# A change to a kernel

A Trainium2 kernel in raw Bass. Each change is traced through the code before it is run; then its result is given, and at the end why.

## The inputs

From the reference program:

~~~python
D_MODEL = 2048
BATCH = 1
SEQ = 256
DEPTH = 1
MLA_HEADS = 8
MLA_Q_RANK = 512
MLA_KV_RANK = 256
MLA_NOPE = 128
MLA_ROPE = 64
MLA_V = 128
ROPE_THETA = 10000.0
Q_BLOCK = 128
GLA_HEADS = 4
GLA_DK = D_MODEL // 2 // GLA_HEADS
GLA_DV = D_MODEL // GLA_HEADS
GLA_GATE_RANK = 16
GLA_TAU = 16.0
GLA_CHUNK = 64
D_FF = 5632
CONV_WIDTH = 3
EPS = 1e-6
IN_SIZES = (MLA_Q_RANK, MLA_KV_RANK, MLA_ROPE,
            GLA_HEADS * GLA_DK, GLA_HEADS * GLA_DK, GLA_HEADS * GLA_DV,
            GLA_GATE_RANK, GLA_HEADS * GLA_DV,
            D_MODEL, D_MODEL)
IN_OFFSETS = tuple(int(v) for v in np.cumsum(IN_SIZES)[:-1])
D_IN = int(sum(IN_SIZES))
kernel_name = 'hybrid_mla_gla_convffn_block'
_drawn_inputs = setup_inputs
def setup_inputs(seed: int = 0) -> dict:
    key = jax.random.key(seed)
    ks = jax.random.split(key, 24)
    def dense(k, shape):
        return jax.random.normal(k, (DEPTH,) + shape, jnp.float32) * (shape[0] ** -0.5)
    def gain(k, n):
        return 1.0 + 0.02 * jax.random.normal(k, (DEPTH, n), jnp.float32)
    def bias(k, n):
        return 0.01 * jax.random.normal(k, (DEPTH, n), jnp.float32)
    return {
        'x': jax.random.normal(ks[0], (BATCH, SEQ, D_MODEL), jnp.float32),
        'c': jax.random.normal(ks[1], (BATCH, D_MODEL), jnp.float32),
        'positions': jnp.broadcast_to(jnp.arange(SEQ, dtype=jnp.int32), (BATCH, SEQ)),
        'w_ada': dense(ks[2], (D_MODEL, 6 * D_MODEL)),
        'b_ada': bias(ks[3], 6 * D_MODEL),
        'g_pre_mix': gain(ks[4], D_MODEL),
        'w_in': dense(ks[5], (D_MODEL, D_IN)),
        'g_q_lat': gain(ks[6], MLA_Q_RANK),
        'w_q_up': dense(ks[7], (MLA_Q_RANK, MLA_HEADS * (MLA_NOPE + MLA_ROPE))),
        'g_kv_lat': gain(ks[8], MLA_KV_RANK),
        'w_kv_up': dense(ks[9], (MLA_KV_RANK, MLA_HEADS * (MLA_NOPE + MLA_V))),
        'w_gla_gate_up': dense(ks[10], (GLA_GATE_RANK, GLA_HEADS * GLA_DK)),
        'b_gla_gate': bias(ks[11], GLA_HEADS * GLA_DK),
        'g_gla_out': gain(ks[12], GLA_DV),
        'w_branch_a': dense(ks[13], (MLA_HEADS * MLA_V, D_MODEL)),
        'w_branch_b': dense(ks[14], (GLA_HEADS * GLA_DV, D_MODEL)),
        'w_mix_out': dense(ks[15], (D_MODEL, D_MODEL)),
        'g_post_mix': gain(ks[16], D_MODEL),
        'g_pre_ffn': gain(ks[17], D_MODEL),
        'w_ffn_up': dense(ks[18], (D_MODEL, 2 * D_FF)),
        'conv_w': jax.random.normal(ks[19], (DEPTH, CONV_WIDTH, 2 * D_FF), jnp.float32) * (CONV_WIDTH ** -0.5),
        'conv_b': bias(ks[20], 2 * D_FF),
        'w_ffn_down': dense(ks[21], (D_FF, D_MODEL)),
        'g_post_ffn': gain(ks[22], D_MODEL),
    }
def setup_inputs(seed=0):
    import zlib
    import numpy as np
    out = dict(_drawn_inputs(seed))
    spreads = {}
    factors = {'g_q_lat': 8.0,
     'g_kv_lat': 8.0,
     'b_gla_gate': 8.0,
     'g_gla_out': 27.17,
     'g_post_mix': 5.118,
     'g_pre_ffn': 13.495,
     'conv_b': 31.135,
     'g_post_ffn': 22.482}
    for name, (base, spread) in spreads.items():
        noise = np.random.default_rng([zlib.crc32(name.encode()), seed]).standard_normal(out[name].shape)
        drawn = base * np.exp(spread * noise) if base else spread * noise
        out[name] = __import__('jax').numpy.asarray(drawn.astype(out[name].dtype))
    for name, factor in factors.items():
        out[name] = (out[name] * factor).astype(out[name].dtype)
    return out
~~~

## The kernel

This version passes the check below. Parts that the changes do not touch are left out, as marked.

~~~python
from contextlib import ExitStack
import numpy as np
import concourse.bass as bass
from concourse import mybir
P = 128
F32 = mybir.dt.float32
F32R = mybir.dt.float32r
I32 = mybir.dt.int32
U8 = mybir.dt.uint8
ALU = mybir.AluOpType
ACT = mybir.ActivationFunctionType
AX = mybir.AxisListType.X
D = 2048
S = 256
NT = S // P
H = 8
NOPE, ROPE, VD = 128, 64, 128
QR, KVR = 512, 256
GH = 4
DK, DV = D // 2 // GH, D // GH
GR = 16
TAU = 16.0
FF = 5632
KT = D // P
EPS = 1e-6
THETA = 10000.0
C_Q = 0
C_KV = C_Q + QR
C_KR = C_KV + KVR
C_GQ = C_KR + ROPE
C_GK = C_GQ + GH * DK
C_GV = C_GK + GH * DK
C_LR = C_GV + GH * DV
C_OG = C_LR + GR
C_GA = C_OG + GH * DV
C_GB = C_GA + D
UC = 512
AC = 1024
RING = 4
ADA_BLOCK = D // P * (D // AC)
MLA_SCALE = float(NOPE + ROPE) ** -0.5
GLA_SCALE = float(DK) ** -0.5
LEVELS = 9
V_BADA, V_C, V_GPRE = 0, 96, 112
V_GQ, V_GKV, V_BGLA, V_GOUT, V_GFFN, V_CB = 128, 132, 134, 142, 146, 162
V_CW = 256
V_END = V_CW + 3 * 2 * FF // P
GROUPS = ([("misc", 8, 4), ("qlat", 8, 4)] + [("gq", 8, 4)] * 2
# ... lines 49 to 52 left out
def starts(name):
    u = t = p = 0
    a = 2 * ADA_BLOCK
    for kind, nu, nt in GROUPS:
        if kind == name:
            return u, t, p, a
        u, t, p = u + nu, t + nt, p + nu // 2 - 1
        if nu in (4, 8) and a < 6 * ADA_BLOCK:
            a += nu // 2
    return u, t, p, a
UNITS = starts("end")[0]
FIRST_OF = {g[0]: starts(g[0]) for g in GROUPS}
def level_masks():
    j, i = np.arange(P)[:, None], np.arange(P)[None, :]
    out = [i == j]
    for lv in range(1, LEVELS - 1):
        h = 1 << (lv - 1)
        out.append((i // (2 * h) == j // (2 * h)) & (j % (2 * h) < h) & (i % (2 * h) >= h))
    return np.concatenate(out, axis=1).astype(np.int32)
def constants():
    ident = np.eye(P, dtype=np.float32)
    rot = np.zeros((P, P), np.float32)
    for b in (0, ROPE):
        for m in range(ROPE // 2):
            rot[b + m + ROPE // 2, b + m] = -1.0
            rot[b + m, b + m + ROPE // 2] = 1.0
    q, k = np.arange(P)[:, None], np.arange(P)[None, :]
    causal = np.where(k <= q, 0.0, -1e30).astype(np.float32)
    inv = 1.0 / (np.float32(THETA) ** (np.arange(0, ROPE, 2, dtype=np.float32) / np.float32(ROPE)))
    inv = np.tile(inv.astype(np.float32), 4)[:, None]
    return np.ascontiguousarray(np.concatenate([ident, rot, causal, inv], axis=1))
def build(nc, ap, out):
# ... lines 85 to 88 left out
    with ctx:
        def sb(name, shape, dt):
            return ctx.enter_context(nc.sbuf_tensor(name, shape, dt))
        def sem(name):
            return ctx.enter_context(nc.semaphore(name))
# ... lines 94 to 100 left out
        ones = sb("ones", [P, P], F32)
        masks = sb("masks", [P, LEVELS - 1, P], U8)
        cos_t = sb("cos_t", [P, S], F32)
        sin_t = sb("sin_t", [P, S], F32)
# ... lines 105 to 112 left out
        def at(kb, name, shape, dt, size_kb):
            words = 1
            for n in shape[1:]:
                words *= n
            assert words * 4 <= size_kb * 1024 and (kb + size_kb) * 1024 <= cap_kb, name
            with nc.sbuf_tensor(name + "_before", [P, max(kb, 0) * 256 + 8], F32):
                with nc.sbuf_tensor(name, shape, dt) as t:
                    pass
            return t
# ... lines 122 to 126 left out
        B = 16
# ... lines 128 to 144 left out
        red = at(B + 37, "red", [P, 2, S], F32, 2)
        masks_i = at(B + 39, "masks_i", [P, LEVELS - 1, P], I32, 4)
        acc_2 = at(B + 128, "acc_2", [P, D], F32, 8)
        lat = at(B + 48, "lat", [P, 6, S], F32, 6)
# ... lines 149 to 163 left out
        w_gate = at(B + 48, "w_gate", [P, GH * DK], F32, 4)
        pre = at(B + 96, "pre", [P, 8, S], F32, 8)
        suf = at(B + 104, "suf", [P, 8, S], F32, 8)
        dec = at(B + 112, "dec", [P, 8, S], F32, 8)
        qk = at(B + 120, "qk", [P, 8, S], F32, 8)
# ... lines 169 to 191 left out
        brow_f = ytmp[:].rearrange("p a t -> p (a t)")
        ps = ctx.enter_context(nc.psum_tensor("ps", [P, 8, UC], F32))
        x_loaded, rows_loaded, const_loaded = sem("x_loaded"), sem("rows_loaded"), sem("const_loaded")
        first_rows_loaded, masks_loaded = sem("first_rows_loaded"), sem("masks_loaded")
        gate_w_loaded, post_loaded, x_again_loaded = sem("gate_w_loaded"), sem("post_loaded"), sem("x_again_loaded")
        post_f_loaded, bias_f_loaded, stored = sem("post_f_loaded"), sem("bias_f_loaded"), sem("stored")
        raw_loaded = [sem(f"raw_loaded{r}") for r in range(RING)]
        ada_loaded = [sem(f"ada_loaded{r}") for r in range(RING)]
        hi_done, lo_done = sem("hi_done"), sem("lo_done")
        pairs_used = sem("pairs_used")
        tile_ready = sem("tile_ready")
        tile_half = sem("tile_half")
        tile_empty = sem("tile_empty")
        ada_used = sem("ada_used")
        acc_zero = sem("acc_zero")
        mod_ready, mod_psum = sem("mod_ready"), sem("mod_psum")
        dve_step, act_step, pool_step = sem("dve_step"), sem("act_step"), sem("pool_step")
        setup_done = sem("setup_done")
        rows_t, vec_ready, c_ready = sem("rows_t"), sem("vec_ready"), sem("c_ready")
        ssq_x, rms_x, norm_x, xt_psum, xt_copied = (sem("ssq_x"), sem("rms_x"), sem("norm_x"), sem("xt_psum"),
                                                    sem("xt_copied"))
        recip_x, attn_zero = sem("recip_x"), sem("attn_zero")
        h_ready, h_hi, h_lo = sem("h_ready"), sem("h_hi"), sem("h_lo")
        angle_ready, table_ready = sem("angle_ready"), sem("table_ready")
        lat_squared, lat_summed, lat_rms, lat_normed, lat_hi, lat_lo = (
            sem("lat_squared"), sem("lat_summed"), sem("lat_rms"), sem("lat_normed"), sem("lat_hi"), sem("lat_lo"))
        rot_ready, rope_done = sem("rot_ready"), sem("rope_done")
        scores_ready, max_ready, exp_done, probs_ready = (sem("scores_ready"), sem("max_ready"), sem("exp_done"),
                                                          sem("probs_ready"))
        pt_ready, pt_copied, ctx_ready, ctx_hi, ctx_lo = (sem("pt_ready"), sem("pt_copied"), sem("ctx_ready"),
                                                          sem("ctx_hi"), sem("ctx_lo"))
        gate_psum, gate_pre, gate_soft, decay_ready = (sem("gate_psum"), sem("gate_pre"), sem("gate_soft"),
                                                       sem("decay_ready"))
        dec_ready, qk_ready, scan_ready, level_ready, level_taken = (
            sem("dec_ready"), sem("qk_ready"), sem("scan_ready"), sem("level_ready"), sem("level_taken"))
        og_psum, og_copied, og_squared, og_summed, og_rms, og_silu, og_gated, og_hi, og_lo = (
            sem("og_psum"), sem("og_copied"), sem("og_squared"), sem("og_summed"), sem("og_rms"), sem("og_silu"),
            sem("og_gated"), sem("og_hi"), sem("og_lo"))
        sig_done, mul_done, merged_ready, merged_hi, merged_lo = (
            sem("sig_done"), sem("mul_done"), sem("merged_ready"), sem("merged_hi"), sem("merged_lo"))
        gate_row, gg_ready = sem("gate_row"), sem("gg_ready")
        rms_y, x1_ready, ssq_1, rms_1, norm_1, x1t_psum, h2_ready, h2_hi, h2_lo = (
            sem("rms_y"), sem("x1_ready"), sem("ssq_1"), sem("rms_1"), sem("norm_1"), sem("x1t_psum"),
# ... lines 235 to 237 left out
        sum_f, rms_f, out_ready = sem("sum_f"), sem("rms_f"), sem("out_ready")
        def halves(t, h):
            v = t[:, :, :].rearrange("p d (b s h) -> p (d b) s h", s=2, h=h)
            return v[:, :, 0, :], v[:, :, 1, :]
        def spread(col, like):
            return col.to_broadcast(list(like.shape))
        class Steps:
            def __init__(self, eng, s):
                self.eng, self.s, self.n = eng, s, 0
            def mark(self, ins):
                ins.then_inc(self.s, 1)
                self.n = self.n + 1
            def wait(self):
                self.eng.wait_ge(self.s, self.n)
        block = ctx.enter_context(nc.Block())
        @block.sync
        def _(sp):
            def load_unit(u, r, src):
                if not isinstance(u, int) or u >= RING:
                    sp.wait_ge(lo_done, u - (RING - 1))
                sp.dma_start(raw[:, r], src).then_inc(raw_loaded[r], 16)
            def load_ada(a, r, src):
                if not isinstance(a, int) or a >= RING:
                    sp.wait_ge(ada_used, a - (RING - 1))
                sp.dma_start(ada[:, r], src).then_inc(ada_loaded[r], 16)
            def two_kt(w, row0, col0):
                return w[bass.ds(row0, 2 * P), bass.ds(col0, UC)].rearrange("(k p) n -> p k n", p=P)
            def ada_src(block_no, kt, half):
                return w_ada[bass.ds(kt * P, P), bass.ds(block_no * D + half * AC, AC)]
            def group(u0, nu, src, a0=None, a_block=None, a_kt=None, slot0=0):
                for j in range(nu):
                    load_unit(u0 + j, (slot0 + j) % RING, src(j))
                    if a0 is not None and j % 2 == 1:
                        n = j // 2
                        load_ada(a0 + n, n % RING, ada_src(a_block, a_kt + n // 2, n % 2))
            def small(dst, src, loaded=rows_loaded):
                sp.dma_start(dst, src).then_inc(loaded, 16)
            def as_rows(v):
                return v.rearrange("(r c) -> r c", c=P)
            def first_ada(half, i):
                for r in range(RING):
                    a = 2 * KT * half + 4 * i + r
                    load_ada(a, r, ada_src(r % 2, 2 * i + r // 2, half))
            def load_misc(j):
                r = j % RING
                rs = w_in[j * 2 * P:(j + 1) * 2 * P, :].rearrange("(k p) n -> p k n", p=P)
                if j >= RING:
                    sp.wait_ge(lo_done, j - (RING - 1))
                sp.dma_start(raw[:, r, :, 0:320], rs[:, :, C_KV:C_KV + 320]).then_inc(raw_loaded[r], 16)
                sp.dma_start(raw[:, r, :, 320:384], rs[:, :, C_KR:C_KR + ROPE]).then_inc(raw_loaded[r], 16)
                sp.dma_start(raw[:, r, :, 384:512], rs[:, :, C_LR:C_LR + P]).then_inc(raw_loaded[r], 16)
# ... lines 289 to 337 left out
            for n in range(4):
# ... lines 339 to 341 left out
                for k in range(2):
                    dst = raw[:, r, k, :].rearrange("p (h e) -> p h e", h=4)
                    sp.dma_start(dst, kvv[:, k, 4 * hh:4 * hh + 4, part * NOPE:part * NOPE + P])\
                        .then_inc(raw_loaded[r], 16)
            s0 = FIRST_OF["gk"][0] % RING
            u0, _, _, a0 = FIRST_OF["gk"]
            with sp.Fori(0, 2) as g:
                group(u0 + 8 * g, 8, lambda j: two_kt(w_in, 256 * j, C_GK + UC * g), a0 + 4 * g, 3, 8 + 2 * g, s0)
            sp.wait_ge(tile_ready, FIRST_OF["gk"][1])
            sp.dma_start(w_gate[0:GR, :], w_gla_gate_up).then_inc(gate_w_loaded, 16)
            u0, _, _, a0 = FIRST_OF["gv"]
            with sp.Fori(0, 2) as g:
                group(u0 + 8 * g, 8, lambda j: two_kt(w_in, 256 * j, C_GV + UC * g), a0 + 4 * g, 3, 12 + 2 * g, s0)
            with sp.Fori(2, 4) as g:
                group(u0 + 8 * g, 8, lambda j: two_kt(w_in, 256 * j, C_GV + UC * g), a0 + 4 * g, 4, 2 * g - 4, s0)
            u0, _, _, a0 = FIRST_OF["og"]
            with sp.Fori(0, 6) as g:
                group(u0 + 8 * g, 8, lambda j: two_kt(w_in, 256 * j, C_OG + UC * g), a0 + 4 * g, 4, 4 + 2 * g, s0)
            with sp.Fori(6, 12) as g:
                group(u0 + 8 * g, 8, lambda j: two_kt(w_in, 256 * j, C_OG + UC * g), a0 + 4 * g, 2, 2 * g - 12, s0)
            sp.wait_ge(og_psum, 8)
            sp.dma_start(gpost_m[:], g_post_mix[0:1, :].to_broadcast([P, D])).then_inc(post_loaded, 16)
            u0, _, _, a0 = FIRST_OF["ba"]
            with sp.Fori(0, 2) as g:
                for n in range(2):
                    group(u0 + 8 * g + 4 * n, 4, lambda j: two_kt(w_branch_a, 256 * j, 2 * UC * g + UC * n),
                          None, None, None, s0)
                    for m in range(2):
                        load_ada(a0 + 4 * g + 2 * n + m, 2 * n + m, ada_src(2, 12 + 2 * g + n, m))
# ... lines 371 to 404 left out
        def _(pe):
            mm = nc.tensor.matmul
            def tile_free(t):
                if not isinstance(t, int) or t >= 4:
                    pe.wait_ge(tile_empty, t - 3)
# ... lines 410 to 430 left out
            def feature_group(u0, t0, nu, moving, slot, kt0=0, moving_ready=None):
                for j in range(0, nu, 2):
                    feature_pair(u0 + j, t0, kt0 + 2 * j, j == nu - 2, moving, (slot + j) % RING, j == 0, moving_ready)
# ... lines 434 to 456 left out
            def mod_columns(n_block, used, bank=4):
                pe.wait_ge(ada_used, used)
                if n_block:
                    pe.wait_ge(mod_ready, n_block)
                for i in range(KT):
                    ins = mm(ps[:, bank, i:i + 1], acc[:, i * P:(i + 1) * P], ones[:, 0:1], start=True, stop=True)
                ins.then_inc(mod_psum, 1)
# ... lines 464 to 528 left out
            def rope_rotate():
                pe.wait_ge(tile_empty, FIRST_OF["kup"][1])
                pe.wait_ge(lat_rms, 1)
                for i in range(4):
                    mm(ps[:, 4 + i // 2, (i % 2) * S:(i % 2 + 1) * S], rot[:], q_rope_in[:, i, :], start=True, stop=True)
                mm(ps[:, 6, 0:S], rot[:], k_rope_in[:], start=True, stop=True).then_inc(rot_ready, 1)
# ... lines 535 to 547 left out
            def transpose_probs(h):
                pe.wait_ge(probs_ready, h + 1)
                if h:
                    pe.wait_ge(pt_copied, h)
                for i in range(3):
                    ins = nc.tensor.transpose(ps[:, 5, i * P:(i + 1) * P], probs[:, h % 3, i * P:(i + 1) * P], ident[:])
                ins.then_inc(pt_ready, 1)
            def context(h):
                pe.wait_ge(pt_copied, h + 1)
                if h:
                    pe.wait_ge(ctx_lo, h)
                else:
                    pe.wait_ge(tile_empty, FIRST_OF["gk"][1])
                hv = slice(h * VD, (h + 1) * VD)
                mm(ps[:, 6, 0:S], v_mla[:, 0, hv], probs_t[:, h % 2, 0:S], start=True, stop=False)
                mm(ps[:, 6, P:S], v_mla[:, 1, hv], probs_t[:, h % 2, S:3 * P], start=False, stop=True)\
                    .then_inc(ctx_ready, 1)
            def mla_at(step):
                h, odd = step // 2, step % 2
                if not odd:
                    if h < H:
                        scores(h)
                    if 0 <= h - 2 < H:
                        context(h - 2)
                elif 0 <= h - 1 < H:
                    transpose_probs(h - 1)
            def gate_preact(n):
                if n == 0:
                    pe.wait_ge(ctx_lo, H)
                    pe.wait_ge(gate_w_loaded, 16)
                else:
                    pe.wait_ge(gate_pre, 4)
                for i in range(4):
                    ft = 4 * n + i
                    ins = mm(ps[:, 6 + i // 2, (i % 2) * S:(i % 2 + 1) * S], w_gate[0:GR, ft * P:(ft + 1) * P],
                             lr_t[0:GR, :], start=True, stop=True)
                ins.then_inc(gate_psum, 1)
            def level(lv):
                pe.wait_ge(qk_ready, lv) if lv else pe.wait_ge(gate_pre, 8)
                if lv:
                    pe.wait_ge(level_taken, lv)
# ... lines 589 to 606 left out
            def gla_out(pr):
                if pr < 2:
                    pe.wait_ge(level_taken, LEVELS)
                    pe.wait_ge(tile_empty, FIRST_OF["og"][1])
                else:
# ... lines 612 to 621 left out
            def gla_norm_sum(hd):
                pe.wait_ge(og_squared, hd + 1)
                for i in range(4):
                    ins = mm(ps[:, 4 + hd // 2, (hd % 2) * S:(hd % 2 + 1) * S], ones[:], o_sq[:, i, :],
                             start=i == 0, stop=i == 3)
                ins.then_inc(og_summed, 1)
# ... lines 628 to 696 left out
            def gate_rows(used, brow):
                pe.wait_ge(ada_used, used)
                for b in range(4):
                    cols = slice(b * UC, (b + 1) * UC)
                    mm(ps[:, 4 + b, :], ones[:], acc[:, cols], start=True, stop=False)
                    row = slice(32 * b, 32 * b + 1)
                    ins = mm(ps[:, 4 + b, :], ones[row, :], brow[row, :], start=False, stop=True)
                ins.then_inc(gate_row, 1)
# ... lines 705 to 727 left out
            with pe.Fori(0, 11) as g:
                for part in range(2):
                    feature_group(u0 + 16 * g + 8 * part, t0 + 8 * g + 4 * part, 8, h2t, s0, moving_ready=h2_lo)
            pe.wait_ge(bias_f_loaded, 16 * 4)
            gate_rows(6 * ADA_BLOCK, brow_f)
            u0, t0, _, _ = FIRST_OF["down"]
            with pe.Fori(0, 2) as g:
                for n in range(2):
                    token_group(u0 + 44 * g + 22 * n, t0 + 4 * g + 2 * n, 22, hid, (s0 + 22 * n) % RING, 2 * n,
                                hid_lo, 1)
        @block.scalar
        def _(act):
            A = nc.scalar.activation
            own = Steps(act, act_step)
            def split(u, slot, loaded, free_sem, free_at):
                act.wait_ge(raw_loaded[slot], loaded)
                if free_sem is not None:
                    act.wait_ge(free_sem, free_at)
                A(w_hi[:, slot], raw[:, slot], ACT.Copy).then_inc(hi_done, 1)
            def loads(u):
                u_q, u_k = FIRST_OF["qup"][0], FIRST_OF["gk"][0]
                return 3 if u < 8 else 2 if u_q <= u < u_k else 1
# ... lines 750 to 752 left out
            def split_at(u0, j, t0, p0, nu=8, nt=4, g=None, per=8):
                u = u0 + 2 + j
                if u >= UNITS:
                    return
                loaded = total[u] if g is None else total[u] + g * (16 * per // RING)
                free = ((pairs_used, p0 + (j - 2) // 2 + 1) if j < nu else (tile_ready, t0 + nt) if j < nu + 2
                        else (pairs_used, p0 + nu // 2))
                split(u, u % RING, loaded, *free)
            def half_tile(t, bank, scale=1.0):
                act.wait_ge(tile_ready, t + 1)
                if not isinstance(t, int) or t >= 2:
                    act.wait_ge(tile_empty, t - 1)
                A(cross[:, bank % 2], ps[:, bank, S:2 * S], ACT.Copy, scale=scale).then_inc(tile_half, 1)
# ... lines 766 to 782 left out
            A(sin_t[:], red[:, 1], ACT.Sin).then_inc(table_ready, 1)
            act.wait_ge(recip_x, 1)
            for t in range(NT):
                A(xn_tok[:, t], x_tok[:, t], ACT.Copy, scale=stat[:, 2 + t:3 + t]).then_inc(norm_x, 1)
# ... lines 787 to 790 left out
            def input_hi(half):
                act.wait_ge(mod_ready, half + 1)
                act.wait_ge(xt_copied, 8)
                for kt in range(8 * half, 8 * half + 8):
                    ins = A(ht[:, kt, 0], xn_t[:, kt], ACT.Identity, bias=mod[:, 0, kt:kt + 1],
                            scale=mod[:, 1, kt:kt + 1])
                    if kt % 4 == 3:
                        ins.then_inc(h_hi, 1)
# ... lines 799 to 804 left out
            def features(u0, t0, p0, nu=8, g=None, per=8, scale=1.0, beside=None, j0=2):
                for j in range(j0, nu):
                    split_at(u0, j, t0, p0, nu, 4, g, per)
                    if beside is not None and j % 2 == 1:
                        beside()
                for f in range(3):
                    half_tile(t0 + f, f, scale)
                split_at(u0, nu, t0, p0, nu, 4, g, per)
                half_tile(t0 + 3, 3, scale)
                split_at(u0, nu + 1, t0, p0, nu, 4, g, per)
                if beside is not None:
                    beside()
# ... lines 817 to 850 left out
            def exps(h):
                act.wait_ge(max_ready, h + 1)
                k = h % 3
                for t in range(NT):
                    part = probs[:, k, t * P:t * P + (t + 1) * P]
                    ins = A(part, part, ACT.Exp, bias=soft[:, k, t:t + 1], scale=MLA_SCALE,
                            accum_out=soft[:, k, 2 + t:3 + t])
                    ins.then_inc(exp_done, 1)
            def copy_probs(h):
                act.wait_ge(pt_ready, h + 1)
                if h >= 2:
                    act.wait_ge(ctx_ready, h - 1)
                A(probs_t[:, h % 2], ps[:, 5, 0:3 * P], ACT.Copy).then_inc(pt_copied, 1)
            def context_hi(h):
                act.wait_ge(ctx_ready, h + 1)
                A(ot[:, h, 0], ps[:, 6, 0:S], ACT.Copy).then_inc(ctx_hi, 1)
            def mla_at(step):
                h, odd = step // 2, step % 2
                if odd:
                    if h < H:
                        exps(h)
                    if 0 <= h - 2 < H:
                        context_hi(h - 2)
                elif 0 <= h - 2 < H:
                    copy_probs(h - 2)
            def log_gate():
                act.wait_ge(gate_pre, 8)
                own.mark(A(dec[:], suf[:], ACT.Abs))
                own.wait()
                own.mark(A(dec[:], dec[:], ACT.Exp, scale=-1.0))
                own.wait()
                A(dec[:], dec[:], ACT.Ln, bias=ones[:, 0:1]).then_inc(gate_soft, 1)
            def decays(lv):
                h = 1 << (lv - 1)
                if lv > 1:
                    act.wait_ge(scan_ready, lv - 1)
                else:
                    act.wait_ge(decay_ready, 1)
                d0, d1 = halves(dec, h)
                A(d1, halves(pre, h)[1], ACT.Exp)
                A(d0, halves(suf, h)[0], ACT.Exp).then_inc(dec_ready, 1)
            def gla_copy(pr):
                act.wait_ge(og_psum, pr + 1)
                A(o_gla[:, 2 * pr:2 * pr + 2, :], ps[:, 6 + pr % 2, :].rearrange("p (k t) -> p k t", k=2), ACT.Copy)\
                    .then_inc(og_copied, 1)
            def gla_square(hd):
                act.wait_ge(og_copied, 2 * hd + 2)
                if hd:
                    act.wait_ge(og_summed, hd)
                A(o_sq[:], o_gla[:, 4 * hd:4 * hd + 4], ACT.Square).then_inc(og_squared, 1)
            steps = [0]
            def beside():
                step = steps[0]
                steps[0] += 1
                mla_at(step)
                if step == 21:
                    log_gate()
                if step % 2 == 1 and 1 <= (step - 21) // 2 <= LEVELS - 1:
                    decays((step - 21) // 2)
                n = step - 40
# ... lines 911 to 1018 left out
                def split_ffn(part, j):
                    split_at(u0 + 8 * part, j, t0 + 8 * g + 4 * part, p0 + 6 * g + 3 * part, 8, 4, g, 16)
                def tap(part, n):
                    ft = part * (FF // P) + 4 * g + n
                    act.wait_ge(tile_empty, t0 + 8 * g + 4 * part + n + 1)
                    dst = conv_a[:, n] if part == 0 else conv_v[:, n]
                    if part == 0 and n == 0:
                        act.wait_ge(hid_ready, 4 * g + 1)
                    A(dst, conv_in[:, n, 2:S + 2], ACT.Identity, bias=vec[:, bass.ds(V_CB + ft, 1)],
                      scale=vec[:, bass.ds(V_CW + 2 * (2 * FF // P) + ft, 1)]).then_inc(conv_first, 1)
                def gelu(n):
                    act.wait_ge(conv_done, 8 * g + n + 2)
                    A(conv_a[:, n], conv_a[:, n], ACT.Gelu_apprx_tanh).then_inc(gelu_done, 1)
                def hidden_hi(n):
                    act.wait_ge(hid_ready, 4 * g + n + 2)
                    A(hid[:, bass.ds(4 * g + n, 1), 0].rearrange("p o t -> p (o t)"), hid_f[:, n % 2], ACT.Copy)\
                        .then_inc(hid_hi, 1)
# ... lines 1036 to 1072 left out
        def _(dve):
            V = nc.vector
            own = Steps(dve, dve_step)
            def chain(ins):
                own.mark(ins)
                own.wait()
            def split(u, slot):
                dve.wait_ge(hi_done, u + 1)
                V.tensor_tensor(w_lo[:, slot], raw[:, slot], w_hi[:, slot].bitcast(F32), ALU.subtract)\
                    .then_inc(lo_done, 1)
            def ada_unit(a, slot, kt, half, loaded, guard=True, dst=acc):
                dve.wait_ge(ada_loaded[slot], loaded)
                if guard:
                    dve.wait_ge(ada_used, a - 1)
                part = dst[:, half * AC:(half + 1) * AC]
                if isinstance(kt, int) and kt == 0:
                    ins = V.tensor_scalar(part, ada[:, slot], c_act[:, 0:1], None, ALU.mult)
                else:
                    ins = V.scalar_tensor_tensor(part, ada[:, slot], c_act[:, bass.ds(kt, 1)], part, ALU.mult, ALU.add)
                ins.then_inc(ada_used, 1)
            def split_at(u0, j, g=None, per=8):
                u = u0 + 2 + j
                if u < UNITS:
                    split(u if g is None else u + per * g, u % RING)
            def ada_at(a, n, kt, g=None, per=8):
                if a is None:
                    return
                av = a + n if g is None else a + n + (per // 2) * g
                loaded = 16 * ((a + n) // RING + 1)
                if g is not None:
                    loaded = loaded + 16 * (per // 2 // RING) * g
                ada_unit(av, (a + n) % RING, kt + n // 2, n % 2, loaded)
            def inner(u0, nu, a=None, kt=None, g=None, per=8, beside=None, j0=2):
                for j in range(j0, nu):
                    split_at(u0, j, g, per)
                    if j % 2 == 1:
                        ada_at(a, j // 2 - 1, kt, g, per)
                        if beside is not None:
                            beside()
            def features(u0, t0, nu, dst, a=None, kt=None, g=None, per=8, scale=None, beside=None,
                         j0=2):
                inner(u0, nu, a, kt, g, per, beside, j0)
                for f in range(4):
                    if f == 3:
                        split_at(u0, nu, g, per)
                    sum_tile(t0 + f, f, dst(f), scale)
                split_at(u0, nu + 1, g, per)
                ada_at(a, nu // 2 - 1, kt, g, per)
                if beside is not None:
                    beside()
            def sum_tile(t, bank, dst, scale=None):
                dve.wait_ge(tile_half, t + 1)
                if scale is None:
                    ins = V.tensor_tensor(dst, ps[:, bank, 0:S], cross[:, bank % 2], ALU.add)
                else:
                    ins = V.scalar_tensor_tensor(dst, ps[:, bank, 0:S], scale, cross[:, bank % 2], ALU.mult, ALU.add)
                ins.then_inc(tile_empty, 1)
# ... lines 1130 to 1140 left out
            for part in (-0.0019350051879882812, -3.019916050561733e-07):
                chain(V.scalar_tensor_tensor(red[:], turn[:], part, red[:], ALU.mult, ALU.add))
            chain(V.tensor_scalar(red[:, 0], red[:, 0], float(np.pi / 2), None, ALU.add))
            V.tensor_scalar(red[:], red[:], 3.1415925, -3.1415925, ALU.min, ALU.max).then_inc(angle_ready, 1)
            dve.wait_ge(c_ready, 1)
            def take_mod(n, dst, base, bank=4):
                dve.wait_ge(mod_psum, n + 1)
                return V.tensor_tensor(mod[:, dst], ps[:, bank, 0:KT], vec[:, base:base + KT], ALU.add)
            def one_plus_times(dst, gain):
                return V.scalar_tensor_tensor(mod[:, dst], mod[:, dst], 1.0, vec[:, gain:gain + KT], ALU.add, ALU.mult)
            def first_ada(half, i, r):
                a = ADA_BLOCK * half + 4 * i + r
                ada_unit(a, r, 2 * i + r // 2, half, 16 * (8 * half + i + 1), not isinstance(a, int) or a >= 2,
                         (acc, acc_2)[r % 2])
            def take_first_mod(half):
                dve.wait_ge(mod_psum, half + 1)
                k0 = 8 * half
                for n in range(2):
                    own.mark(V.tensor_tensor(mod[:, n, k0:k0 + 8], ps[:, 4, 8 * n:8 * n + 8],
                                             vec[:, V_BADA + n * KT + k0:V_BADA + n * KT + k0 + 8], ALU.add))
                own.wait()
                V.scalar_tensor_tensor(mod[:, 1, k0:k0 + 8], mod[:, 1, k0:k0 + 8], 1.0,
                                       vec[:, V_GPRE + k0:V_GPRE + k0 + 8], ALU.add, ALU.mult).then_inc(mod_ready, 1)
                dve.wait_ge(mod_ready, half + 1)
            def input_f(q):
                for kt in range(4 * q, 4 * q + 4):
                    ins = V.tensor_scalar(h_f[:, kt], xn_t[:, kt], mod[:, 1, kt:kt + 1], mod[:, 0, kt:kt + 1],
                                          ALU.mult, ALU.add)
                ins.then_inc(h_ready, 1)
            def input_lo(q):
                dve.wait_ge(h_hi, q + 1)
                dve.wait_ge(h_ready, q + 1)
                ks = slice(4 * q, 4 * q + 4)
                V.tensor_tensor(ht[:, ks, 1], h_f[:, ks], ht[:, ks, 0].bitcast(F32), ALU.subtract).then_inc(h_lo, 1)
# ... lines 1175 to 1177 left out
            dve.wait_ge(rms_x, 1)
            V.reciprocal(stat[:, 2:4], stat[:, 2:4]).then_inc(recip_x, 1)
            dve.wait_ge(masks_loaded, 16)
            V.tensor_copy(masks[:], masks_i[:])
# ... lines 1182 to 1208 left out
            def latents_at(step):
                if step == 0:
                    dve.wait_ge(lat_rms, 1)
                    chain(V.reciprocal(lat_r[:], lat_r[:]))
                if step == 1:
                    for i in range(6):
# ... lines 1215 to 1246 left out
            for i in range(4):
                V.tensor_tensor(rope_tmp[:, i % 2], ps[:, 4 + i // 2, (i % 2) * S:(i % 2 + 1) * S], sin_t[:], ALU.mult)
                chain(V.tensor_tensor(q_rope[:, i], q_rope_in[:, i], cos_t[:], ALU.mult))
                V.tensor_tensor(q_rope[:, i], q_rope[:, i], rope_tmp[:, i % 2], ALU.add).then_inc(rope_done, 1)
            V.tensor_tensor(rope_tmp[:, 0], ps[:, 6, 0:S], sin_t[:], ALU.mult)
            chain(V.tensor_tensor(k_rope[:], k_rope_in[:], cos_t[:], ALU.mult))
            V.tensor_tensor(k_rope[:], k_rope[:], rope_tmp[:, 0], ALU.add).then_inc(rope_done, 1)
            def mask_and_max(h):
                dve.wait_ge(scores_ready, h + 1)
# ... lines 1256 to 1258 left out
                def diagonal(v):
                    return v.rearrange("p (a b) -> p a b", b=2 * P)[:, :, 0:P]
                V.tensor_copy(probs[:, k, P:2 * P], ps[:, 4, P:2 * P])
                bias = causal[:].rearrange("p (o n) -> p o n", o=1).to_broadcast([P, 2, P])
                chain(V.tensor_tensor(diagonal(probs[:, k]), diagonal(ps[:, 4]), bias, ALU.add))
                V.tensor_reduce(soft[:, k, 0:1], probs[:, k, 0:P], AX, ALU.max)
                chain(V.tensor_reduce(soft[:, k, 1:2], probs[:, k, P:3 * P], AX, ALU.max))
                V.tensor_scalar(soft[:, k, 0:2], soft[:, k, 0:2], -MLA_SCALE, None, ALU.mult).then_inc(max_ready, 1)
            def normalise(h):
                dve.wait_ge(exp_done, 2 * h + 2)
                k = h % 3
                chain(V.reciprocal(soft[:, k, 4:6], soft[:, k, 2:4]))
                V.tensor_scalar(probs[:, k, 0:P], probs[:, k, 0:P], soft[:, k, 4:5], None, ALU.mult)
                V.tensor_scalar(probs[:, k, P:3 * P], probs[:, k, P:3 * P], soft[:, k, 5:6], None, ALU.mult)\
                    .then_inc(probs_ready, 1)
            def context_lo(h):
                dve.wait_ge(ctx_hi, h + 1)
                V.tensor_tensor(ot[:, h, 1], ps[:, 6, 0:S], ot[:, h, 0].bitcast(F32), ALU.subtract).then_inc(ctx_lo, 1)
            def mla_at(step):
                h, odd = step // 2, step % 2
                if odd:
                    if h < H:
                        mask_and_max(h)
                    if 0 <= h - 2 < H:
                        context_lo(h - 2)
                elif 0 <= h - 1 < H:
                    normalise(h - 1)
            def gate_bias(n):
                dve.wait_ge(gate_psum, n + 1)
                for i in range(4):
                    ft = 4 * n + i
                    V.tensor_scalar(suf[:, ft], ps[:, 6 + i // 2, (i % 2) * S:(i % 2 + 1) * S],
                                    vec[:, V_BGLA + ft:V_BGLA + ft + 1], None, ALU.add).then_inc(gate_pre, 1)
            def log_decay():
                dve.wait_ge(gate_soft, 1)
                chain(V.scalar_tensor_tensor(pre[:], suf[:], 0.0, dec[:], ALU.min, ALU.subtract))
                V.tensor_scalar(pre[:], pre[:], 1.0 / TAU, None, ALU.mult)
                V.memset(suf[:], 0.0).then_inc(decay_ready, 1)
                dve.wait_ge(decay_ready, 1)
            def products(lv):
                h = 1 << (lv - 1)
                dve.wait_ge(dec_ready, lv)
                dve.wait_ge(level_ready, lv)
                V.tensor_tensor(halves(qk, h)[1], halves(q_gla, h)[1], halves(dec, h)[1], ALU.mult)
                V.tensor_tensor(halves(qk, h)[0], halves(k_gla, h)[0], halves(dec, h)[0], ALU.mult).then_inc(qk_ready, 1)
            def scan(lv):
                h = 1 << (lv - 1)
                p0, p1 = halves(pre, h)
                s0_, _ = halves(suf, h)
                chain(V.tensor_tensor(s0_, s0_, spread(p1[:, :, h - 1:h], s0_), ALU.add))
                V.tensor_tensor(p1, p1, spread(p0[:, :, h - 1:h], p1), ALU.add).then_inc(scan_ready, 1)
                dve.wait_ge(scan_ready, lv)
            def select(lv):
                dve.wait_ge(level_ready, lv + 1)
                def by_head(b, n=P):
                    return ps[:, b, 0:GH * n].rearrange("p (h n) -> p h n", h=GH)
                if lv == 0:
                    dve.wait_ge(attn_zero, 2)
                    m = masks[:, 0:1, :].to_broadcast([P, GH, P])
                    V.copy_predicated(attn0[:, :, 0:P], m, by_head(6))
                    V.copy_predicated(attn1[:], m, by_head(7)).then_inc(level_taken, 1)
                elif lv < LEVELS - 1:
                    h = 1 << (lv - 1)
                    def second(v):
                        return v.rearrange("p (b s h) -> p b s h", s=2, h=h)[:, :, 1]
                    m = second(masks[:, lv])
                    for b, dst in ((6, attn0[:, :, 0:P]), (7, attn1)):
                        for hd in range(GH):
                            src = ps[:, b, hd * P // 2:(hd + 1) * P // 2].rearrange("p (b h) -> p b h", h=h)
                            ins = V.copy_predicated(second(dst[:, hd]), m, src)
                    ins.then_inc(level_taken, 1)
                else:
                    V.tensor_copy(attn0[:, :, P:S], by_head(6)).then_inc(level_taken, 1)
                dve.wait_ge(level_taken, lv + 1)
# ... lines 1333 to 1338 left out
                    own.wait()
                    part = o_gla[:, 4 * i:4 * i + 4]
                    own.mark(V.tensor_tensor(part, part, o_r[:, i:i + 1].to_broadcast([P, 4, S]), ALU.mult))
                else:
                    own.wait()
                    dve.wait_ge(og_silu, 1)
                    part, gate = (b[:].rearrange("p (h i) t -> p h i t", i=4)[:, :, i] for b in (o_gla, og))
                    V.scalar_tensor_tensor(part, part, vec[:, V_GOUT + i:V_GOUT + i + 1], gate, ALU.mult, ALU.mult)\
                        .then_inc(og_gated, 1)
            steps = [0]
            def beside():
                step = steps[0]
                steps[0] += 1
                mla_at(step)
                if step in (20, 21):
                    gate_bias(step - 20)
                if step == 22:
                    log_decay()
                if step % 2 == 0 and 1 <= (step - 22) // 2 <= LEVELS - 1:
                    lv = (step - 22) // 2
                    products(lv)
                    if lv < LEVELS - 1:
                        scan(lv)
                if step % 2 == 1 and 0 <= (step - 25) // 2 <= LEVELS - 1:
                    select((step - 25) // 2)
                if 52 <= step < 64:
                    gla_norm(step - 52)
            def column(buf, n):
                return buf[:, bass.ds(n, 1)].rearrange("p o t -> p (o t)")
            beside()
            u0, t0, _, a0 = FIRST_OF["gk"]
            for g in range(2):
                features(u0 + 8 * g, t0 + 4 * g, 8, lambda f: k_gla[:, 4 * g + f], a0 + 4 * g, 8 + 2 * g, beside=beside)
            u0, t0, _, a0 = FIRST_OF["gv"]
            for g in range(4):
                if g == 2:
                    take_mod(2, 3, V_BADA + 3 * KT).then_inc(mod_ready, 1)
                kt = 12 + 2 * g if g < 2 else 2 * g - 4
                inner(u0 + 8 * g, 8, a0 + 4 * g, kt, beside=beside)
                for t in range(NT):
                    n = t0 + 2 * g + t
                    if t == 1:
                        for j in (8, 9):
                            split_at(u0 + 8 * g, j)
# ... lines 1383 to 1390 left out
            for g in range(4):
                if g == 2:
                    chain(take_mod(3, 4, V_BADA + 4 * KT, 6))
                    one_plus_times(4, V_GFFN).then_inc(mod_ready, 1)
                kt = 12 + 2 * g if g < 2 else 2 * g - 4
# ... lines 1396 to 1425 left out
            def gate_gain(n, dst, gpost):
                dve.wait_ge(gate_row, n + 1)
                for b in range(4):
                    cols = slice(b * UC, (b + 1) * UC)
                    ins = V.tensor_tensor(dst[:, cols], ps[:, 4 + b, :], gpost[:, cols], ALU.mult)
                ins.then_inc(gg_ready, 1)
# ... lines 1432 to 1438 left out
            with dve.Fori(0, 4) as g:
                own.n = n0 + 4 * g
                inner(u0, 8, a0, 2 * g, g)
                for f in range(7):
                    if f == 3:
                        split_at(u0, 8, g)
                    if f < 4:
                        sum_tile(t0 + 4 * g + f, f, ytmp[:, f % 2])
                        dve.wait_ge(tile_empty, t0 + 4 * g + f + 1)
                        y, gb = ytmp[:, f % 2], column(gate_b, 4 * g + f)
                        chain(V.tensor_tensor(y, y, gb, ALU.mult))
                        V.tensor_tensor(gb, y, column(gate_a, 4 * g + f), ALU.add).then_inc(merged_ready, 1)
                    if f == 3:
                        split_at(u0, 9, g)
# ... lines 1453 to 1460 left out
            with dve.Fori(0, 2) as g:
                for n in range(2):
                    a, kt = a0 + 4 * n, 8 + 4 * g + 2 * n
                    inner(u0 + 8 * n, 8, a, kt, g, 16)
                    for t in range(NT):
# ... lines 1466 to 1472 left out
                        V.tensor_tensor(x1[:, t, cols], ps[:, bank, :], gg_m[:, cols], ALU.mult).then_inc(tile_empty, 1)
            V.tensor_reduce(stat[:, 16:18], stat[:, 8:16].rearrange("p (t n) -> p t n", t=2), AX, ALU.add)\
                .then_inc(sum_f, 1)
            dve.wait_ge(rms_y, 1)
            chain(V.reciprocal(stat[:, 18:20], stat[:, 18:20]))
            dve.wait_ge(x_again_loaded, 16)
            dve.wait_ge(tile_empty, FIRST_OF["ffn"][1])
            for t in range(NT):
                V.scalar_tensor_tensor(x1[:, t], x1[:, t], stat[:, 18 + t:19 + t], x_again[:, t], ALU.mult, ALU.add)\
                    .then_inc(x1_ready, 1)
            dve.wait_ge(x1_ready, 2)
            dve.wait_ge(rms_1, 1)
            chain(V.reciprocal(stat[:, 6:8], stat[:, 6:8]))
            for t in range(NT):
                V.tensor_scalar(xn1[:, t], x1[:, t], stat[:, 6 + t:7 + t], None, ALU.mult).then_inc(norm_1, 1)
            for b in range(1, 8, 2):
                dve.wait_ge(x1t_psum, b + 1)
                for k in range(2):
                    kt = 2 * b + k
                    ins = V.tensor_scalar(h2_f[:, kt], ps[:, b, k * S:(k + 1) * S], mod[:, 4, kt:kt + 1],
                                          mod[:, 3, kt:kt + 1], ALU.mult, ALU.add)
                ins.then_inc(h2_ready, 1)
                for q in {1: (), 3: (0,), 5: (1,), 7: (2, 3)}[b]:
# ... lines 1496 to 1499 left out
            dve.wait_ge(ada_used, 6 * ADA_BLOCK)
            chain(V.memset(conv_in[:, :, 0:2], 0.0))
            for n, s in enumerate((conv_done, hid_ready, hid_lo)):
                V.memset(hid_f[:, 0, n:n + 1], 0.0).then_inc(s, 1)
# ... lines 1504 to 1508 left out
            with dve.Fori(0, FF // UC) as g:
                own.n = n0 + 8 * g
                def sum_conv(part, f):
                    if part or f == 0:
                        dve.wait_ge(conv_done, 8 * g + (f + 2 if part else 1))
                    sum_tile(t0 + 8 * g + 4 * part + f, f, conv_in[:, f, 2:S + 2])
                def taps(part, n):
                    ft = part * (FF // P) + 4 * g + n
                    dve.wait_ge(conv_first, 8 * g + 4 * part + n + 1)
                    dst = conv_a[:, n] if part == 0 else conv_v[:, n]
                    chain(V.scalar_tensor_tensor(dst, conv_in[:, n, 1:S + 1],
                                                 vec[:, bass.ds(V_CW + 2 * FF // P + ft, 1)], dst,
                                                 ALU.mult, ALU.add))
                    V.scalar_tensor_tensor(dst, conv_in[:, n, 0:S], vec[:, bass.ds(V_CW + ft, 1)], dst,
                                           ALU.mult, ALU.add).then_inc(conv_done, 1)
                def hidden(n):
                    dve.wait_ge(gelu_done, 4 * g + n + 1)
                    dve.wait_ge(hid_lo, 4 * g + max(n, 1))
                    dve.wait_ge(conv_done, 8 * g + 4 + n + 2)
                    V.tensor_tensor(hid_f[:, n % 2], conv_a[:, n], conv_v[:, n], ALU.mult).then_inc(hid_ready, 1)
                def hidden_lo(n):
                    dve.wait_ge(hid_hi, 4 * g + n + 1)
                    V.tensor_tensor(column(hid[:, :, 1], 4 * g + n), hid_f[:, n % 2],
                                    column(hid[:, :, 0], 4 * g + n).bitcast(F32), ALU.subtract).then_inc(hid_lo, 1)
# ... lines 1533 to 1560 left out
            for g in range(2):
                for n in range(2):
# ... lines 1563 to 1568 left out
                    for t in range(NT):
# ... lines 1570 to 1573 left out
                        dve.wait_ge(tile_half, t0 + 4 * g + bank + 1)
                        cols = slice((2 * g + n) * UC, (2 * g + n + 1) * UC)
                        V.tensor_tensor(f_tok[:, t, cols], ps[:, bank, :], gg_f[:, cols], ALU.mult)\
                            .then_inc(tile_empty, 1)
            V.tensor_reduce(stat[:, 20:22], stat[:, 8:16].rearrange("p (t n) -> p t n", t=2), AX, ALU.add)\
                .then_inc(sum_f, 1)
            dve.wait_ge(rms_f, 1)
            chain(V.reciprocal(stat[:, 22:24], stat[:, 22:24]))
            dve.wait_ge(tile_empty, FIRST_OF["down"][1] + 8)
            for n in range(4):
                t, c0 = n // 2, (n % 2) * (D // 2)
                part = f_tok[:, t, c0:c0 + D // 2]
                V.scalar_tensor_tensor(part, part, stat[:, 22 + t:23 + t], x1[:, t, c0:c0 + D // 2], ALU.mult, ALU.add)\
                    .then_inc(out_ready, 1)
        @block.gpsimd
        def _(pool):
            nc.gpsimd.memset(eps_t[:], EPS).then_inc(setup_done, 1)
            nc.gpsimd.memset(ones[:], 1.0).then_inc(setup_done, 1)
            pool.wait_ge(gate_psum, 1)
            nc.gpsimd.memset(attn0[:], 0.0).then_inc(attn_zero, 1)
            nc.gpsimd.memset(attn1[:], 0.0).then_inc(attn_zero, 1)
def kernel(**inputs):
    import concourse.bacc as bacc
    from concourse.bass_utils import run_bass_kernel_spmd
    names = ["x", "c", "positions", "w_ada", "b_ada", "g_pre_mix", "w_in", "g_q_lat", "w_q_up", "g_kv_lat",
             "w_kv_up", "w_gla_gate_up", "b_gla_gate", "g_gla_out", "w_branch_a", "w_branch_b", "w_mix_out",
             "g_post_mix", "g_pre_ffn", "w_ffn_up", "conv_w", "conv_b", "w_ffn_down", "g_post_ffn"]
    nc = bacc.Bacc("TRN2", target_bir_lowering=False, num_devices=1, dynamic_dma_scratch_size=1024)
    arrays = {f"in_{n}": np.ascontiguousarray(inputs[n]) for n in names}
    arrays["in_constants"] = constants()
    arrays["in_masks"] = level_masks()
    args = []
    for n, a in arrays.items():
        t = nc.dram_tensor(n, a.shape, mybir.dt.from_np(a.dtype), kind="ExternalInput").ap()
        args.append(t[0] if n[3:].startswith("w_") else t)
    out = nc.dram_tensor("out", (1, S, D), F32, kind="ExternalOutput").ap()
    build(nc, args, out)
    r = run_bass_kernel_spmd(nc, [arrays], core_ids=[0])
    return r.results[0]["out"]
~~~

## The check

Each version is built for the chip and then run in the instruction-level simulator with its race detector on. The run must end, and the outputs must be finite and agree with the reference within bounds. A version can fail by a data race, a semaphore race, a deadlock, NaN or inf, wrong values, a read of memory that it has not written, or a refusal by the build. The simulator fills memory that was never written with NaN and refuses most reads of bytes that still belong to an earlier tile.

## Change 1, to the kernel above

~~~diff
--- before.py
+++ after.py
@@ -210,7 +210,7 @@
         rows_t, vec_ready, c_ready = sem("rows_t"), sem("vec_ready"), sem("c_ready")
         ssq_x, rms_x, norm_x, xt_psum, xt_copied = (sem("ssq_x"), sem("rms_x"), sem("norm_x"), sem("xt_psum"),
                                                     sem("xt_copied"))
-        recip_x, attn_zero = sem("recip_x"), sem("attn_zero")
+        recip_x, attn_zero, suffix_ready = sem("recip_x"), sem("attn_zero"), sem("suffix_ready")
         h_ready, h_hi, h_lo = sem("h_ready"), sem("h_hi"), sem("h_lo")
         angle_ready, table_ready = sem("angle_ready"), sem("table_ready")
         lat_squared, lat_summed, lat_rms, lat_normed, lat_hi, lat_lo = (
@@ -1301,13 +1301,6 @@
                 dve.wait_ge(level_ready, lv)
                 V.tensor_tensor(halves(qk, h)[1], halves(q_gla, h)[1], halves(dec, h)[1], ALU.mult)
                 V.tensor_tensor(halves(qk, h)[0], halves(k_gla, h)[0], halves(dec, h)[0], ALU.mult).then_inc(qk_ready, 1)
-            def scan(lv):
-                h = 1 << (lv - 1)
-                p0, p1 = halves(pre, h)
-                s0_, _ = halves(suf, h)
-                chain(V.tensor_tensor(s0_, s0_, spread(p1[:, :, h - 1:h], s0_), ALU.add))
-                V.tensor_tensor(p1, p1, spread(p0[:, :, h - 1:h], p1), ALU.add).then_inc(scan_ready, 1)
-                dve.wait_ge(scan_ready, lv)
             def select(lv):
                 dve.wait_ge(level_ready, lv + 1)
                 def by_head(b, n=P):
@@ -1357,8 +1350,6 @@
                 if step % 2 == 0 and 1 <= (step - 22) // 2 <= LEVELS - 1:
                     lv = (step - 22) // 2
                     products(lv)
-                    if lv < LEVELS - 1:
-                        scan(lv)
                 if step % 2 == 1 and 0 <= (step - 25) // 2 <= LEVELS - 1:
                     select((step - 25) // 2)
                 if 52 <= step < 64:
@@ -1592,6 +1583,15 @@
             pool.wait_ge(gate_psum, 1)
             nc.gpsimd.memset(attn0[:], 0.0).then_inc(attn_zero, 1)
             nc.gpsimd.memset(attn1[:], 0.0).then_inc(attn_zero, 1)
+            for lv in range(1, LEVELS - 1):
+                h = 1 << (lv - 1)
+                p0, p1 = halves(pre, h)
+                s0, _ = halves(suf, h)
+                pool.wait_ge(dec_ready, lv)
+                nc.gpsimd.tensor_tensor(s0, s0, spread(p1[:, :, h - 1:h], s0), ALU.add).then_inc(suffix_ready, 1)
+                pool.wait_ge(suffix_ready, lv)
+                nc.gpsimd.tensor_tensor(p1, p1, spread(p0[:, :, h - 1:h], p1), ALU.add).then_inc(scan_ready, 1)
+                pool.wait_ge(scan_ready, lv)
 def kernel(**inputs):
     import concourse.bacc as bacc
     from concourse.bass_utils import run_bass_kernel_spmd
~~~

### Trace

1. The diff, hunk by hunk.
- Hunk 1 adds the semaphore `suffix_ready`.
- Hunk 2 removes the VectorE `scan(lv)`: two `tensor_tensor` adds on `suf` and `pre`, one `chain` on `dve_step`, the increment of `scan_ready` and `dve.wait_ge(scan_ready, lv)`.
- Hunk 3 removes the call `scan(lv)` from VectorE's `beside`, for lv 1 to 7.
- Hunk 4 adds a GpSimd loop, lv 1 to 7, with the same two adds on `suf` and `pre` (each [128, 8, 256] fp32 in SBUF), waits on `dec_ready`, `suffix_ready`, `scan_ready`, and increments of the last two.

2. The new semaphore. Each trip increments `suffix_ready` once and waits for lv: values 1, 4, 7 at trips 1, 4, 7. GpSimd is its only user. The Trainium skill ("Trainium Architecture — The Big Picture") gives 256 hardware semaphores per core, of which some are reserved. The printed declarations come to 73 up to line 233, plus about 20 more; one added name stays under that.

3. Waits that left with `scan`. They are the `chain` wait on `dve_step` between the two adds, and `dve.wait_ge(scan_ready, lv)`. Earlier, the scan also stood behind the waits of `products(lv)`: `dve.wait_ge(dec_ready, lv)` and `dve.wait_ge(level_ready, lv)`. `dve_step` now receives seven increments fewer. `Steps` counts `self.n` in Python at each `mark`, so later waits shrink with it. The loops use `own.n = n0 + 4 * g` and `n0 + 8 * g`. The lines setting `n0` are left out.

4. Does the first GpSimd access meet finished data? The last writers before it are in `log_decay`: `V.tensor_scalar(pre[:], pre[:], 1.0 / TAU, ...)` and `V.memset(suf[:], 0.0).then_inc(decay_ready, 1)`. ScalarE `decays(1)` does `act.wait_ge(decay_ready, 1)`, reads `pre` and `suf`, and its second activation increments `dec_ready` to 1. GpSimd waits `dec_ready >= 1`. The write of `pre` carries no increment of its own; the increment sits on the next instruction of the same engine. ScalarE's read of `pre` in `decays(1)` depends on that same edge, and GpSimd comes strictly after it. Both buffers are written whole, under these names, before the loop starts.

5. Does GpSimd overwrite what ScalarE still reads? `decays(lv)` reads `halves(pre, h)[1]` and then `halves(suf, h)[0]`, exactly the halves the scan writes. `pool.wait_ge(dec_ready, lv)` precedes both writes. Only `decays` increments `dec_ready` in the printed lines, once per level, so value lv means `decays(lv)`. This is the semaphore and value that guarded the VectorE scan, so the write-after-read edge is carried over unchanged.

6. Does ScalarE read before the scan lands? `decays(lv)` for lv > 1 does `act.wait_ge(scan_ready, lv - 1)`. The increment is on the `pre` add, and the `suf` add has completed before that add issues, by `pool.wait_ge(suffix_ready, lv)`. `decays(2)` needs 1, `decays(5)` needs 4, `decays(8)` needs 7. The loop `range(1, LEVELS - 1)` gives seven increments, matching the old `lv < LEVELS - 1`.

7. The loop by hand. `halves` views a row of 8 × 256 as (d b) s h.
- lv 1, h 1: 1024 blocks; `s0` is [128, 1024, 1]; `s0 += p1[.., 0]`, then `p1 += p0[.., 0]`.
- lv 2, h 2: 512 blocks; `s0` [128, 512, 2] adds `p1[.., 1]` broadcast over 2.
- lv 4, h 8: 128 blocks; column 7 is broadcast over 8.
- lv 7, h 64: 16 blocks; column 63 is broadcast over 64.
The first add reads the last column of `p1`, which the second add rewrites. The `suffix_ready` wait orders them, so the suffix takes the old value as it did under `chain`. In the second add the broadcast input lies in `p0`, disjoint from the output `p1`. The arithmetic is the same fp32 add on the same elements.

8. GpSimd against itself. The Trainium skill ("GPSIMD Engine Reference") warns that consecutive instructions there are no barrier between cores, and asks for a semaphore wait where one reads partitions that a different core wrote in the preceding one. Trip lv + 1 reads `suf` and `pre` halves written in trip lv. `pool.wait_ge(scan_ready, lv)` ends each trip, and `suffix_ready` covers the `suf` write. The instruction before the loop is the memset of `attn1`, which touches neither `pre` nor `suf`; all three are live together from `log_decay` on.

9. What did `dve.wait_ge(scan_ready, lv)` protect on VectorE? It ordered scan lv before scan lv + 1, now handled by step 8. `products` reads `dec`, `q_gla`, `k_gla` and writes `qk`; `select` touches PSUM, `masks`, `attn0`, `attn1`. None is `pre` or `suf`. For later reuse of those bytes: scan 7 completes before `decays(8)`, which precedes `products(8)` by `dec_ready >= 8`, so VectorE still learns of the last scan two steps after the old point. `level`, `gla_out` and `gla_norm` are partly left out.

10. An indirect edge: `dec` is read by `products(lv)` and rewritten by `decays(lv + 1)`.
- Old code: `scan(lv)` followed `products(lv)` on VectorE, and `scan_ready` reaching lv released `decays(lv + 1)`. That was the only wait inside `decays`, and it placed the rewrite of `dec` after the reads in `products(lv)`.
- New code: `scan_ready` comes from GpSimd, which waits on `dec_ready` and never on `qk_ready`.
- `products(1)` at VectorE step 24 reads `halves(dec, 1)[1]` and `[0]`, the whole of `dec`. `decays(2)` at ScalarE step 25 writes `d1` and `d0` for h 2, the whole of `dec` again.

11. Does another printed wait order `products(lv)` before `decays(lv + 1)`? ScalarE also waits on VectorE through `tile_empty` in `half_tile` and, through TensorE, `pairs_used` in `split_at`.
- Both engines call `beside` after `split_at` at odd j, with step counters. `products` runs at step 22 + 2·lv, `decays(lv + 1)` at 23 + 2·lv, one step later.
- Between ScalarE's `beside` at j and at j + 2 it splits units u0 + j + 3 and u0 + j + 4, waiting `pairs_used >= p0 + (j - 2) // 2 + 1` for the new j. For j = 5 that is p0 + 2, the second pair, units u0 + 2 and u0 + 3.
- VectorE split those before its `beside` at j = 3, where it had just split u0 + 5. The wait therefore reaches an earlier VectorE point, not that `beside`.
- `raw_loaded` for unit u0 + 7 follows `lo_done >= u0 + 4`, also incremented before VectorE's `beside` at j = 3.
`feature_pair` and the callers on ScalarE are left out. A group boundary may add an edge for some levels, but a group holds four steps, so seven level pairs include inner ones. No printed ScalarE line waits on `qk_ready`, `level_ready` or `level_taken`.

12. Legality and progress. All GpSimd operands are fp32 in SBUF from partition 0, with three-dimensional patterns; the Trainium skill ("PSUM — Partial Sum Buffer") bars GpSimd from PSUM only, and none is used. The cycle `decays(lv)`, scan lv, `decays(lv + 1)` always advances, so no deadlock arises. No space is added.

13. Weighing. The accesses to `pre` and `suf` are closed by `dec_ready`, `suffix_ready` and `scan_ready`. The lost edge is the one of steps 10 and 11: ScalarE's write of `dec` in `decays(lv + 1)` is unordered against VectorE's read in `products(lv)`. `products` also stalls on `level_ready`, which widens the window. Wrong values would come only after that conflict. The forecast is a data race on `dec`, at the earliest between `products(1)` and `decays(2)`.

Verdict before the run: it fails with a data race (chance of passing: 10 in 100).

### Result

The version failed with a data race.

~~~text
RaceCondition: Single-core race (core 0)
WRITE(dec) without proper synchronization with prior op READ(dec) which is DVE instruction #402, but this WRITE is only synchronized with DVE instructions through #400.
Prior Instruction I-9190 : DVE TensorTensor wait:S[level_ready]>=1 out=[dt.float32@qk_set+1:[[2048, 128], [2, 1024]]] in=[dt.float32@q_gla_set+1:[[2048, 128], [2, 1024]], dt.float32@dec_set+1:[[2048, 128], [2, 1024]]] op=AluOpType.mult 
Current Instruction I-6936 : ACT Activation wait:S[scan_ready]>=1 out=[dt.float32@dec_set+2:[[2048, 128], [4, 512], [1, 2]]] in=[dt.float32@pre_set+2:[[2048, 128], [4, 512], [1, 2]], 0, 1, 0] func=ActivationFunctionType.Exp 
~~~

## Trying a fix

Steps 10 and 11 found this fault. Message: `products(1)` reads `dec` in DVE instruction #402; the `decays(2)` write, after `scan_ready>=1`, is ordered only through #400. ScalarE needs `qk_ready >= lv - 1`; waiting there leaves GpSimd's adds free of `products`.

~~~diff
--- before.py
+++ after.py
@@ -885,4 +885,5 @@
                 if lv > 1:
                     act.wait_ge(scan_ready, lv - 1)
+                    act.wait_ge(qk_ready, lv - 1)
                 else:
                     act.wait_ge(decay_ready, 1)
~~~

`qk_ready` rises once per level, on the second product, so `lv - 1` places both reads of `dec` before its rewrite by `decays(lv)`. No deadlock is expected: `products(lv - 1)` needs only `dec_ready` and `level_ready` at `lv - 1`, and VectorE already had to pass it before the old scan. The remaining risk is a left-out line that leaned on the removed VectorE waits; it looks small. Chance of passing: 88 in 100.

The patched version passed the check.

The run confirms that the wait on `qk_ready` closes the reported race and that no other fault shows; the patched version was not run on a chip. It cures the fault. It gives up only the unsafe overlap of `decays(lv)` with `products(lv - 1)`. "Free of `products`" holds within one level: the next level's adds follow it through `dec_ready`. A GpSimd wait on `qk_ready >= lv` before the `pre` add would also order it (not run).

## Why change 1 failed

The rule, from the Trainium skill ("Trainium Architecture — The Big Picture"): engines run in parallel and synchronize only through semaphores, and unsynchronized access to the same memory is a real hazard. Before the change, VectorE's queue put the scan behind the multiplies, so its increment of `scan_ready` also meant that `dec` had been read. A chip is exposed too: a late multiply would take the next level's decays (not run).

The trace in hindsight. The forecast was right. Step 10 decided it by finding the edge that `scan_ready` carried implicitly, and step 13 named the pair that the message reports.

Step 2 is false in its count: "73 up to line 233, plus about 20 more". The printed declarations of the original kernel give 102 semaphores, counting four each for `raw_loaded` and `ada_loaded`, with further lines left out; one added name still fits.

Step 11 rested on left-out lines (`feature_pair`, the ScalarE callers), and step 3 on the unseen `n0`. The message settles the first doubt for this pair: no indirect wait reaches the read. The patched version's pass in the simulator raised nothing against `n0` or the GpSimd accesses to `pre` and `suf`.

To carry over. When a compute instruction that increments a semaphore moves to another engine, list the compute instructions that stood before it on the old queue: each waiter was also ordered after those reads and writes. Check that wherever an access after a waiter conflicts with one of them, including in buffers the moved code never touches, some wait still orders the two.
